# A change to a kernel

A Trainium2 kernel in Tile. Each change is traced through the code before it is run; then its result is given, and at the end why.

## The inputs

From the reference program:

~~~python
D_MODEL = 2048
BATCH = 1
SEQ = 512
DEPTH = 1
CHUNK = 64
EPS = 1e-6
MIN_FORGET = 1e-30
A_VAL = 128
A_KEY = 128
A_VW = D_MODEL // 2
A_HEADS = A_VW // A_VAL
A_KW = A_HEADS * A_KEY
B_WIDTH = D_MODEL // 2
B_WINDOWS = (2, 4, 8, 16)
B_GROUPS = len(B_WINDOWS)
B_GW = B_WIDTH // B_GROUPS
IN_SIZES = (A_KW, A_KW, A_VW, A_VW, B_WIDTH, B_WIDTH, D_MODEL, D_MODEL)
IN_COLS = sum(IN_SIZES)
IN_SPLITS = [int(v) for v in np.cumsum(IN_SIZES)[:-1]]
kernel_name = "hybrid_hgrn2_pool_gated_trunk"
_drawn_inputs = setup_inputs
def setup_inputs(seed: int = 0) -> dict:
    key = jax.random.key(seed)
    ks = jax.random.split(key, 16)
    nrm = jax.random.normal
    f32 = jnp.float32
    return {
        "x": nrm(ks[0], (BATCH, SEQ, D_MODEL), f32),
        "c": nrm(ks[1], (BATCH, D_MODEL), f32),
        "w_ada": nrm(ks[2], (DEPTH, D_MODEL, 3 * D_MODEL), f32) * (0.5 * D_MODEL ** -0.5),
        "b_ada": nrm(ks[3], (DEPTH, 3 * D_MODEL), f32) * 0.02,
        "norm_pre": 1.0 + 0.1 * nrm(ks[4], (DEPTH, D_MODEL), f32),
        "norm_post": 1.0 + 0.1 * nrm(ks[5], (DEPTH, D_MODEL), f32),
        "w_in": nrm(ks[6], (DEPTH, D_MODEL, IN_COLS), f32) * D_MODEL ** -0.5,
        "lower_bounds": nrm(ks[7], (DEPTH, A_KW), f32),
        "hgrn_norm": 1.0 + 0.1 * nrm(ks[8], (DEPTH, A_VW), f32),
        "pool_w": nrm(ks[9], (DEPTH, B_GROUPS, B_GW, B_GW), f32) * B_GW ** -0.5,
        "pool_scale": 1.0 + 0.1 * nrm(ks[10], (DEPTH, B_WIDTH), f32),
        "w_proj_a": nrm(ks[11], (DEPTH, A_VW, D_MODEL), f32) * A_VW ** -0.5,
        "w_proj_b": nrm(ks[12], (DEPTH, B_WIDTH, D_MODEL), f32) * B_WIDTH ** -0.5,
        "w_out": nrm(ks[13], (DEPTH, D_MODEL, D_MODEL), f32) * D_MODEL ** -0.5,
    }
def setup_inputs(seed=0):
    import zlib
    import numpy as np
    out = dict(_drawn_inputs(seed))
    spreads = {}
    factors = {}
    for name, (base, spread) in spreads.items():
        noise = np.random.default_rng([zlib.crc32(name.encode()), seed]).standard_normal(out[name].shape)
        drawn = base * np.exp(spread * noise) if base else spread * noise
        out[name] = __import__('jax').numpy.asarray(drawn.astype(out[name].dtype))
    for name, factor in factors.items():
        out[name] = (out[name] * factor).astype(out[name].dtype)
    return out
~~~

## The kernel

This version passes the check below.

~~~python
from contextlib import ExitStack, nullcontext
from itertools import cycle
import concourse.bass as bass
import concourse.tile as tile
from concourse import mybir
from concourse.masks import make_identity
from concourse._compat import with_exitstack
F32 = mybir.dt.float32
F32R = mybir.dt.float32r
I32 = mybir.dt.int32
AF = mybir.ActivationFunctionType
ALU = mybir.AluOpType
P = 128
D = 2048
S = 512
KT = D // P
TT = S // P
NH = 8
EPS = 1e-6
MIN_FORGET = 1e-30
CH = 64
LN_SPLIT = 2.0**50
D0, D1, D2, D3, D4, D5, D6 = 20, 10, 12, 10, 6, 5, 6
WINDOWS = (2, 4, 8, 16)
OFF_Q, OFF_F, OFF_V, OFF_ZA = 0, 1024, 2048, 3072
OFF_VB, OFF_ZB, OFF_GA, OFF_GB = 4096, 5120, 6144, 8192
@with_exitstack
def trunk(ctx, tc, x, c, w_ada, b_ada, norm_pre, norm_post, w_in, lower_bounds, hgrn_norm,
          pool_w, pool_scale, w_proj_a, w_proj_b, w_out, out):
    nc = tc.nc
    x, w_ada, w_in, out = x[0], w_ada[0], w_in[0], out[0]
    pool_w, w_proj_a, w_proj_b, w_out = pool_w[0], w_proj_a[0], w_proj_b[0], w_out[0]
    const = ctx.enter_context(tc.tile_pool(name="const", bufs=1))
    act = ctx.enter_context(tc.tile_pool(name="act", bufs=1))
    ring = ctx.enter_context(tc.tile_pool(name="ring", bufs=1))
    small = ctx.enter_context(tc.tile_pool(name="small", bufs=2))
    dram = ctx.enter_context(tc.tile_pool(name="dram", bufs=1, space=bass.MemoryType.DRAM))
    ps = ctx.enter_context(tc.tile_pool(name="ps", bufs=4, space=bass.MemoryType.PSUM))
    pg = ctx.enter_context(tc.tile_pool(name="pg", bufs=4, space=bass.MemoryType.PSUM))
    def t_h(name, dt=F32R):
        return act.tile([P, S], dt, tag="h", bufs=32, name=name)
    def t_s(name, dt=F32):
        return act.tile([P, S], dt, tag="s", bufs=32, name=name)
    def t_w(name, n=S, dt=F32):
        return act.tile([P, 528], dt, tag="w", bufs=10, name=name)[:, :n]
    def t_ps(name):
        return ps.tile([P, S], F32, tag="ps", name=name)
    def t_pg(name):
        return pg.tile([P, S], F32, tag="pg", name=name)
    last_load = [None]
    def load(dst, src):
        if last_load[0] is None:
            d = nc.sync.dma_start(dst, src)
        else:
            with tc.issue_after(last_load[0]):
                d = nc.sync.dma_start(dst, src)
        last_load[0] = ins_of(d)
    last_hi, last_w = [None], [None]
    turn = cycle((0, 1))
    def ins_of(d):
        return getattr(d, "ins", d)
    in_order, last_mm = [False], [None]
    def matmul(o, lhsT, rhs, start, stop):
        if in_order[0] and last_mm[0] is not None:
            with tc.issue_after(last_mm[0]):
                d = nc.tensor.matmul(o, lhsT, rhs, start=start, stop=stop)
        else:
            d = nc.tensor.matmul(o, lhsT, rhs, start=start, stop=stop)
        last_mm[0] = ins_of(d)
    def transpose(o, src):
        with tc.issue_after(last_mm[0]):
            last_mm[0] = ins_of(nc.tensor.transpose(o, src, ident))
    steps, wait, heads_done = [], [0], []
    def tick(n=1):
        wait[0] -= n
        while steps and wait[0] <= 0:
            try:
                wait[0] += next(steps[0])
            except StopIteration:
                steps.pop(0)
        if not steps:
            wait[0] = 0
    def finish_heads(n):
        while steps and len(heads_done) < n:
            tick(1)
    ident = const.tile([P, P], F32, name="ident")
    make_identity(nc, ident)
    ones = const.tile([P, P], F32, name="ones")
    nc.vector.memset(ones, 1.0)
    ones_v = const.tile([P, P], F32R, name="ones_v")
    nc.vector.tensor_scalar(ones_v, ones, 1.0 / P, None, op0=ALU.mult)
    eps_t = const.tile([P, 1], F32, name="eps_t")
    nc.vector.memset(eps_t, EPS)
    scan_mask = const.tile([P, S], F32, name="scan_mask")
    nc.vector.memset(scan_mask, 1.0)
    nc.vector.memset(scan_mask.rearrange("p (c t) -> p c t", t=CH)[:, :, 0:1], 0.0)
    inv_pos = const.tile([P, 16], F32, name="inv_pos")
    for i in range(16):
        nc.gpsimd.memset(inv_pos[:, i:i + 1], 1.0 / (i + 1))
    def band_mask(name, step, lo, hi, m, nb):
        t = const.tile([P, nb * m], F32, name=name)
        nc.gpsimd.memset(t, 1.0)
        v = t.rearrange("p (b r) -> p b r", r=m)
        nc.gpsimd.affine_select(out=v, in_=v, compare_op=ALU.is_ge, fill=0.0, base=-lo,
                                pattern=[[-step, nb], [0, m]], channel_multiplier=1)
        nc.gpsimd.affine_select(out=v, in_=v, compare_op=ALU.is_ge, fill=0.0, base=hi,
                                pattern=[[step, nb], [0, m]], channel_multiplier=-1)
        return t
    masks = {m: [band_mask(f"mask_{m}_{i}", 4 * m, i * m, i * m + m - 1, (3 - i) * m, P // (4 * m)) for i in range(3)]
             for m in (2, 8)}
    mask_pair = const.tile([P, P], F32, name="mask_pair")
    for i in range(2):
        nc.gpsimd.tensor_copy(mask_pair.rearrange("p (b two) -> p b two", two=2)[:, :, i], band_mask(f"mask_pair_{i}", 2, 0, i, 1, CH))
    vec_in = const.tile([96, P], F32, name="vec_in")
    R_C, R_NP, R_SH, R_SC, R_LB, R_HN, R_PS, NR = 0, 16, 32, 48, 64, 72, 80, 88
    for r0, r1, src in (
        (R_C, R_NP, c), (R_NP, R_SH, norm_pre), (R_SH, R_LB, b_ada[:, 0:2 * D]),
        (R_LB, R_HN, lower_bounds), (R_HN, R_PS, hgrn_norm), (R_PS, NR, pool_scale),
    ):
        nc.scalar.dma_start(vec_in[r0:r1, :], src.rearrange("o (r p) -> (o r) p", p=P))
    def w_piece(name, src, k0, nk, c0, n, eng=None):
        raw = ring.tile([P, nk, n], F32, tag="raw", bufs=4, name=f"{name}_raw")
        load(raw, src[k0 * P:(k0 + nk) * P, c0:c0 + n].rearrange("(k p) n -> p k n", p=P))
        hi = ring.tile([P, nk, n], F32R, tag="whi", bufs=4, name=f"{name}_hi")
        lo = ring.tile([P, nk, n], F32R, tag="wlo", bufs=4, name=f"{name}_lo")
        last_w[0] = ins_of(nc.scalar.copy(hi, raw))
        (eng or (nc.gpsimd if steps and next(turn) else nc.vector)).tensor_sub(lo, raw, hi.bitcast(F32))
        return hi, lo
    def split(name, src, alloc, eng=None):
        hi, lo = alloc(f"{name}_hi", F32R), alloc(f"{name}_lo", F32R)
        last_hi[0] = ins_of(nc.scalar.copy(hi, src))
        (eng or nc.vector).tensor_sub(lo, src, hi.bitcast(F32))
        return hi, lo
    def mm3(o, wh, wl, xh, xl, first, last):
        matmul(o, wh, xh, first, False)
        matmul(o, wh, xl, False, False)
        matmul(o, wl, xh, False, last)
        if in_order[0]:
            tick()
    vp = t_pg("vec_ps")
    nc.tensor.transpose(vp[:, :NR], vec_in[:NR, :], ident[:NR, :NR])
    vec = const.tile([P, NR], F32, name="vec")
    nc.vector.tensor_copy(vec, vp[:, :NR])
    c_act = const.tile([P, KT], F32, name="c_act")
    nc.scalar.activation(c_act, vec[:, R_C:R_NP], AF.Silu)
    lb_raw = vec[:, R_LB:R_HN]
    lb = const.tile([P, NH], F32, name="lb")
    oml = const.tile([P, NH], F32, name="oml")
    lb_e = const.tile([P, NH], F32, name="lb_e")
    lb_r = const.tile([P, NH], F32, name="lb_r")
    lb_m = const.tile([P, NH], F32, name="lb_m")
    nc.vector.tensor_copy(lb_m, lb_raw)
    nc.vector.tensor_sub(lb_e, lb_raw, lb_m)
    nc.scalar.activation(lb_e, lb_e, AF.Exp)
    nc.vector.reciprocal(lb_r, lb_e)
    nc.vector.tensor_mul(lb_e, lb_e, lb_r)
    nc.vector.tensor_sub(lb, lb_e, lb_e)
    nc.vector.tensor_scalar(oml, lb, -1.0, 1.0, op0=ALU.mult, op1=ALU.add)
    ada_acc = {}
    def ada_sum(k, k0, n, src):
        if k < 2:
            ada_acc[k0, k] = t_w(f"ada_acc_{k0}_{k}", n)
        acc = ada_acc[k0, k % 2]
        if k < 2:
            nc.vector.tensor_scalar(acc, src, c_act[:, k:k + 1], None, op0=ALU.mult)
        else:
            nc.vector.scalar_tensor_tensor(acc, src, c_act[:, k:k + 1], acc, op0=ALU.mult, op1=ALU.add)
        if k == KT - 1:
            nc.vector.tensor_add(acc, acc, ada_acc[k0, 0])
            ada_acc[k0] = acc
    def ada(k0, nk, rows=range(KT)):
        n = 2 * nk * P
        for k in rows:
            a = (t_h(f"ada_{k0}_{k}", F32) if k0 < 4 else t_s(f"ada_{k0}_{k}"))[:, :n]
            load(a.rearrange("p (s n) -> p s n", s=2),
                 w_ada[k * P:(k + 1) * P, 0:2 * D].rearrange("p (s n) -> p s n", s=2)[:, :, k0 * P:(k0 + nk) * P])
            ada_sum(k, k0, n, a)
    for kr in range(0, KT, 4):
        a0 = ring.tile([P, 4, 2, P], F32, tag="raw", bufs=4, name=f"ada_0_{kr}")
        for i in range(2):
            load(a0[:, :, i], w_ada[kr * P:(kr + 4) * P, i * D:i * D + P].rearrange("(r p) n -> p r n", p=P))
        for r in range(4):
            ada_sum(kr + r, 0, 2 * P, a0[:, r].rearrange("p s n -> p (s n)"))
    xq = [[t_s(f"x_{t}_{j}") for j in range(4)] for t in range(TT)]
    for t in range(TT):
        for j in range(4):
            load(xq[t][j], x[t * P:(t + 1) * P, j * S:(j + 1) * S])
    def rstd_of(ssum, n, tag, r):
        v = small.tile([P, 1], F32, tag=f"{tag}_v", name=f"{tag}_v")
        r0 = small.tile([P, 1], F32, tag=f"{tag}_r", name=f"{tag}_r")
        y = small.tile([P, 1], F32, tag=f"{tag}_y", name=f"{tag}_y")
        nc.vector.tensor_scalar(v, ssum, 1.0 / n, EPS, op0=ALU.mult, op1=ALU.add)
        nc.scalar.activation(r0, v, AF.Sqrt)
        nc.vector.reciprocal(r0, r0)
        nc.vector.scalar_tensor_tensor(y, r0, r0, v, op0=ALU.mult, op1=ALU.mult)
        nc.vector.tensor_scalar(y, y, -0.5, 1.5, op0=ALU.mult, op1=ALU.add)
        nc.vector.tensor_mul(r, r0, y)
    g_base = const.tile([P, KT], F32, name="g_base")
    nc.vector.scalar_tensor_tensor(g_base, vec[:, R_SC:R_LB], 1.0, vec[:, R_NP:R_SH], op0=ALU.add, op1=ALU.mult)
    warm = small.tile([P, 1], F32, tag="warm", name="warm")
    nc.scalar.activation(warm, lb_e[:, 0:1], AF.Sqrt)
    ssx = const.tile([P, TT, 4], F32, name="ssx")
    rx = const.tile([P, TT], F32, name="rx")
    diag = [const.tile([P, P], F32, name=f"diag_{t}") for t in range(TT)]
    with tc.high_priority():
        for t in range(TT):
            for j in range(4):
                junk = t_w(f"junk_{t}_{j}")
                nc.scalar.activation(junk, xq[t][j], AF.Square, accum_out=ssx[:, t, j:j + 1])
            s1 = small.tile([P, 1], F32, tag="s1", name=f"ssx_{t}")
            nc.vector.reduce_sum(s1, ssx[:, t], axis=mybir.AxisListType.X)
            rstd_of(s1, D, "rx", rx[:, t:t + 1])
            rx_done = nc.vector.tensor_scalar(diag[t], ident, rx[:, t:t + 1], None, op0=ALU.mult)
    hh, hl = [None] * KT, [None] * KT
    def make_h(k0, nk):
        acc = ada_acc[k0]
        mp = t_pg(f"mod_ps_{k0}")
        for i in range(2 * nk):
            nc.tensor.matmul(mp[:, i:i + 1], acc[:, i * P:(i + 1) * P], ones[:, 0:1], start=True, stop=True)
        sh = const.tile([P, nk], F32, name=f"sh_{k0}")
        g = const.tile([P, nk], F32, name=f"g_{k0}")
        for r in range(nk):
            k = k0 + r
            nc.scalar.activation(g[:, r:r + 1], mp[:, nk + r:nk + r + 1], AF.Identity,
                                 scale=vec[:, R_NP + k:R_NP + k + 1], bias=g_base[:, k:k + 1])
            nc.scalar.activation(sh[:, r:r + 1], mp[:, r:r + 1], AF.Identity, bias=vec[:, R_SH + k:R_SH + k + 1])
        for r in range(nk):
            k = k0 + r
            tp = t_pg(f"xT_{k}")
            for t in range(TT):
                o, xs = tp[:, t * P:(t + 1) * P], xq[t][k // 4][:, (k % 4) * P:(k % 4 + 1) * P]
                if k < 4:
                    nc.tensor.matmul(o, xs, diag[t], start=True, stop=True)
                else:
                    nc.tensor.transpose(o, xs, ident)
            hf = t_w(f"hf_{k}")
            nc.scalar.activation(hf, tp, AF.Identity, scale=g[:, r:r + 1], bias=sh[:, r:r + 1])
            hh[k], hl[k] = split(f"h_{k}", hf, t_h, nc.gpsimd)
    def cols(name, src, k0, nk, c0, xh, xl, outs, k_first, k_last, eng=None):
        cols_mm(w_piece(name, src, k0, nk, c0, P * len(outs), eng), k0, nk, xh, xl, outs, k_first, k_last)
    def cols_mm(w, k0, nk, xh, xl, outs, k_first, k_last):
        wh, wl = w
        for m, o in enumerate(outs):
            for r in range(nk):
                k = k0 + r
                mm3(o, wh[:, r, m * P:(m + 1) * P], wl[:, r, m * P:(m + 1) * P],
                    xh[k], xl[k], k == k_first, k == k_last)
    def proj2(name, src, nk, c0, xh, xl, outs):
        for k0 in range(0, nk, 4):
            cols(f"{name}_{k0}", src, k0, 4, c0, xh, xl, outs, 0, nk - 1)
    def in2(name, c0):
        outs = [t_ps(f"{name}_ps0"), t_ps(f"{name}_ps1")]
        proj2(name, w_in, KT, c0, hh, hl, outs)
        return outs
    a_raw, q_t, v_t = [None] * NH, [None] * NH, [[None] * TT for _ in range(2)]
    def evac_f(h, p):
        a_raw[h] = t_s(f"a_{h}")
        nc.scalar.copy(a_raw[h], p)
    def evac_q(h, p):
        q_t[h] = t_s(f"q_{h}")
        nc.scalar.activation(q_t[h], p, AF.Silu)
    def v_half(i):
        outs = [t_ps(f"v_{i}_ps{t}") for t in range(TT)]
        for k0 in range(0, KT, 2):
            wh, wl = w_piece(f"v_{i}_{k0}", w_in, k0, 2, OFF_V + i * S, S)
            for r in range(2):
                k = k0 + r
                for t in range(TT):
                    sl = slice(t * P, (t + 1) * P)
                    matmul(outs[t], hh[k][:, sl], wh[:, r], k == 0, False)
                    matmul(outs[t], hh[k][:, sl], wl[:, r], False, False)
                    matmul(outs[t], hl[k][:, sl], wh[:, r], False, k == KT - 1)
                    tick()
        for t in range(TT):
            v_t[i][t] = t_s(f"v_{i}_{t}")
            if t % 2:
                nc.scalar.copy(v_t[i][t], outs[t])
            else:
                nc.vector.tensor_copy(v_t[i][t], outs[t])
    y_dram = [dram.tile([NH, P, S], F32, name="ya_dram"), dram.tile([NH, P, S], F32, name="yb_dram")]
    sz_a = [None] * NH
    o_sb = [None] * NH
    def hgrn(h):
        lb_h, oml_h = lb[:, h:h + 1], oml[:, h:h + 1]
        sg = t_w(f"sg_{h}")
        nc.scalar.activation(sg, a_raw[h], AF.Sigmoid)
        kk = t_w(f"k_{h}")
        nc.scalar.activation(kk, a_raw[h], AF.Sigmoid, scale=-1.0)
        nc.vector.tensor_scalar(kk, kk, oml_h, None, op0=ALU.mult)
        nc.vector.tensor_scalar(sg, sg, oml_h, lb_h, op0=ALU.mult, op1=ALU.add)
        nc.vector.tensor_scalar(sg, sg, MIN_FORGET, None, op0=ALU.max)
        l1 = t_w(f"l1_{h}")
        nc.vector.tensor_scalar(l1, sg, 1.0 / LN_SPLIT, None, op0=ALU.min)
        nc.vector.tensor_scalar(sg, sg, 1.0 / LN_SPLIT, None, op0=ALU.max)
        nc.scalar.activation(l1, l1, AF.Ln, scale=LN_SPLIT)
        nc.scalar.activation(sg, sg, AF.Ln)
        nc.vector.tensor_add(l1, l1, sg)
        v2 = lambda t: t.rearrange("p (b two) -> p b two", two=2)
        kp, qp = t_w(f"kp_{h}"), t_w(f"qp_{h}")
        nc.scalar.activation(v2(kp)[:, :, 0], v2(l1)[:, :, 1], AF.Exp, scale=0.5)
        nc.scalar.activation(v2(kp)[:, :, 1], v2(l1)[:, :, 1], AF.Exp, scale=-0.5)
        q = q_t[h]
        nc.vector.tensor_mul(v2(qp)[:, :, 0], v2(q)[:, :, 0], v2(kp)[:, :, 1])
        nc.vector.tensor_mul(v2(qp)[:, :, 1], v2(q)[:, :, 1], v2(kp)[:, :, 0])
        nc.vector.tensor_mul(kp, kk, kp)
        L = sg
        nc.vector.tensor_tensor_scan(L, scan_mask, l1, 0.0, op0=ALU.mult, op1=ALU.add)
        sd = t_w(f"sd_{h}")
        nc.gpsimd.memset(sd, 0.0)
        sc = sd.rearrange("p (c t) -> p c t", c=TT)
        def quarter_operands(m):
            nb = P // (4 * m)
            E = t_w(f"E_{h}_{m}")
            Er, Lr = (t.rearrange("p (b r) -> p b r", r=m) for t in (E, L))
            nc.vector.tensor_sub(Er, Lr[:, :, m - 1:m].to_broadcast([P, S // m, m]), Lr)
            nc.scalar.activation(E, E, AF.Exp)
            nc.vector.tensor_mul(E, kk, E)
            qs = []
            for half in range(2):
                qt = t_w(f"qs_{h}_{m}_{half}", 384)
                sl = slice(half * 256, half * 256 + 256)
                Lv, qv = (t[:, sl].rearrange("p (c b n) -> p c b n", c=2, n=4 * m) for t in (L, q))
                dst = [qt.rearrange("p (c t) -> p c t", c=2)[:, :, c0:c0 + w * 32].rearrange("p c (b n) -> p c b n", n=w * m)
                       for c0, w in ((0, 3), (96, 2), (160, 1))]
                for i in range(3):
                    nc.vector.tensor_sub(dst[i], Lv[:, :, :, (i + 1) * m:],
                                         Lv[:, :, :, (i + 1) * m - 1:(i + 1) * m].to_broadcast([P, 2, nb, (3 - i) * m]))
                nc.scalar.activation(qt, qt, AF.Exp)
                for i in range(3):
                    nc.vector.tensor_mul(dst[i], qv[:, :, :, (i + 1) * m:], dst[i])
                qs.append(qt)
            return E, qs
        def quarter_scores(m, E, qs):
            nb = P // (4 * m)
            for half in range(2):
                o = t_pg(f"lv_{h}_{m}_{half}")[:, :384].rearrange("p (c t) -> p c t", c=2)
                for c in range(2):
                    cc = 2 * half + c
                    matmul(o[:, c], E[:, cc * P:(cc + 1) * P], qs[half][:, c * 192:(c + 1) * 192], True, True)
                sv = sc[:, 2 * half:2 * half + 2].rearrange("p c (b n) -> p c b n", n=4 * m)
                for i, (c0, w) in enumerate(((0, 3), (96, 2), (160, 1))):
                    nc.vector.copy_predicated(
                        sv[:, :, :, (i + 1) * m:],
                        masks[m][i].rearrange("p (b n) -> p b n", n=w * m).bitcast(I32).unsqueeze(1).to_broadcast([P, 2, nb, w * m]),
                        o[:, :, c0:c0 + w * 32].rearrange("p c (b n) -> p c b n", n=w * m))
        E2 = quarter_operands(2)
        yield D0
        po = t_pg(f"po_{h}")
        for cc in range(TT):
            sl = slice(cc * P, (cc + 1) * P)
            matmul(po[:, sl], kp[:, sl], qp[:, sl], True, True)
        nc.vector.copy_predicated(sc, mask_pair.bitcast(I32).unsqueeze(1).to_broadcast([P, TT, P]),
                                  po.rearrange("p (c t) -> p c t", c=TT))
        E8 = quarter_operands(8)
        yield D1
        quarter_scores(2, *E2)
        m = 32
        Lv, qv, kv = (t.rearrange("p (b two r) -> p b two r", two=2, r=m) for t in (L, q, kk))
        ref = Lv[:, :, 0, m - 1:m].to_broadcast([P, 8, m])
        E = t_w(f"E_{h}_{m}")
        Ev = E.rearrange("p (two b r) -> p two b r", two=2, r=m)
        nc.vector.tensor_sub(Ev[:, 0], ref, Lv[:, :, 0, :])
        nc.vector.tensor_sub(Ev[:, 1], Lv[:, :, 1, :], ref)
        nc.scalar.activation(E, E, AF.Exp)
        nc.vector.tensor_mul(Ev[:, 0], kv[:, :, 0, :], Ev[:, 0])
        nc.vector.tensor_mul(Ev[:, 1], qv[:, :, 1, :], Ev[:, 1])
        Lc = L.rearrange("p (c t) -> p c t", t=CH)
        T = Lc[:, :, CH - 1]
        R = t_w(f"R_{h}")
        nc.vector.tensor_sub(R.rearrange("p (c t) -> p c t", t=CH), Lc[:, :, CH - 1:CH].to_broadcast([P, 8, CH]), Lc)
        nc.scalar.activation(R, R, AF.Exp)
        G = small.tile([P, 2, 8], F32, tag="G", name=f"G_{h}")
        nc.gpsimd.memset(G, 0.0)
        T4 = T.rearrange("p (a b) -> p a b", b=4)
        G4 = G[:, 0].rearrange("p (a b) -> p a b", b=4)
        nc.gpsimd.tensor_copy(G4[:, :, 0], T4[:, :, 1])
        nc.gpsimd.tensor_copy(G4[:, :, 3], T4[:, :, 2])
        nc.gpsimd.tensor_copy(G[:, 1, 2:3], T[:, 3:4])
        nc.gpsimd.tensor_add(G[:, 1, 1:2], G[:, 1, 2:3], T[:, 2:3])
        nc.gpsimd.tensor_add(G[:, 1, 0:1], G[:, 1, 1:2], T[:, 1:2])
        nc.gpsimd.tensor_copy(G[:, 1, 5:6], T[:, 4:5])
        nc.gpsimd.tensor_add(G[:, 1, 6:7], G[:, 1, 5:6], T[:, 5:6])
        nc.gpsimd.tensor_add(G[:, 1, 7:8], G[:, 1, 6:7], T[:, 6:7])
        nc.scalar.activation(G, G, AF.Exp)
        A = t_w(f"A_{h}")
        nc.scalar.activation(A, L, AF.Exp)
        nc.vector.tensor_mul(A, q, A)
        nc.vector.tensor_mul(R, kk, R)
        yield D2
        quarter_scores(8, *E8)
        def scaled(dst, src, c0, g):
            nc.vector.tensor_mul(dst.rearrange("p (c t) -> p c t", t=CH),
                                 src[:, c0 * CH:c0 * CH + dst.shape[1]].rearrange("p (c t) -> p c t", t=CH),
                                 G[:, g, c0:c0 + dst.shape[1] // CH].unsqueeze(2).to_broadcast([P, dst.shape[1] // CH, CH]))
        X, Y = t_w(f"X_{h}"), t_w(f"Y_{h}")
        scaled(Y[:, 0:256], R, 0, 1)
        scaled(Y[:, 256:512], A, 4, 1)
        scaled(X[:, 0:128], R, 0, 0)
        scaled(X[:, 128:256], A, 2, 0)
        scaled(X[:, 256:384], R, 4, 0)
        scaled(X[:, 384:512], A, 6, 0)
        yield D3
        pair = t_pg(f"lv_{h}_32").rearrange("p (e c t) -> p e c t", e=2, c=TT)
        for cc in range(TT):
            sl = slice(cc * CH, (cc + 1) * CH)
            matmul(pair[:CH, 0, cc], E[:, sl], E[:, 256 + cc * CH:256 + (cc + 1) * CH], True, True)
            matmul(pair[:CH, 1, cc], R[:, cc * P:cc * P + CH], A[:, cc * P + CH:(cc + 1) * P], True, True)
        sv = sd.rearrange("p (c b two r) -> p c b two r", c=TT, two=2, r=m)
        for b in range(2):
            nc.vector.tensor_copy(sv[b * CH:b * CH + m, :, b, 1, :], pair[b * m:(b + 1) * m, 0, :, b * m:(b + 1) * m])
        nc.vector.tensor_copy(sc[:CH, :, CH:], pair[:CH, 1])
        far = t_pg(f"far_{h}")
        matmul(far[:, 0:128], X[:, 0:128], X[:, 128:256], True, True)
        matmul(far[:, 128:256], X[:, 256:384], X[:, 384:512], True, True)
        for i in range(2):
            transpose(far[:, 256 + i * P:256 + (i + 1) * P], Y[:, i * P:(i + 1) * P])
        so = t_w(f"so_{h}")
        nc.scalar.copy(so, far)
        yield D4
        V = [v_t[h // 4][t][:, (h % 4) * P:(h % 4 + 1) * P] for t in range(TT)]
        sp = t_pg(f"state_{h}")[:, :P]
        for i in range(2):
            matmul(sp, so[:, 256 + i * P:256 + (i + 1) * P], V[i], i == 0, i == 1)
        st = t_w(f"state_{h}_sb", P)
        nc.scalar.copy(st, sp)
        yield D5
        op = t_pg(f"o_{h}")
        matmul(op[:, 0:128], V[0], sd[:, 0:128], True, False)
        matmul(op[:, 128:256], V[0], so[:, 0:128], False, False)
        matmul(op[:, 128:256], V[1], sd[:, 128:256], False, False)
        matmul(op[:, 256:384], V[2], sd[:, 256:384], False, False)
        matmul(op[:, 384:512], V[2], so[:, 128:256], False, False)
        matmul(op[:, 384:512], V[3], sd[:, 384:512], False, False)
        matmul(op[:, 256:512], st, Y[:, 256:512], False, True)
        o = t_s(f"o_{h}")
        nc.scalar.copy(o, op)
        sq = t_w(f"sq_{h}")
        nc.scalar.activation(sq, op, AF.Square)
        sqh, sql = split(f"sq_{h}", sq, lambda name, dt: t_w(name, S, dt))
        yield D6
        ms = t_pg(f"ms_{h}")
        matmul(ms, ones_v, sqh, True, False)
        matmul(ms, ones_v, sql, False, True)
        nc.scalar.activation(sq, ms, AF.Sqrt, bias=eps_t)
        nc.vector.reciprocal(sq, sq)
        nc.vector.tensor_mul(o, o, sq)
        o_sb[h] = o
        heads_done.append(h)
    def gate_a(h, p):
        sz = t_w(f"sza_{h}")
        nc.scalar.activation(sz, p, AF.Silu)
        sz_a[h] = sz
    def finish_a(h):
        y = o_sb[h]
        nc.vector.scalar_tensor_tensor(y, y, vec[:, R_HN + h:R_HN + h + 1], sz_a[h], op0=ALU.mult, op1=ALU.mult)
        nc.gpsimd.dma_start(y_dram[0][h], y)
    pooled = [None] * NH
    def pool_tile(i, p):
        w = WINDOWS[i // 2]
        v = t_w(f"vb_{i}", 528)
        nc.vector.memset(v[:, 0:16], 0.0)
        nc.scalar.copy(v[:, 16:528], p)
        cur, n, lo = v, 1, 0
        while n < w:
            nxt = t_w(f"vb_{i}_{n}", 528)
            lo += n
            nc.vector.tensor_add(nxt[:, lo:528], cur[:, lo:528], cur[:, lo - n:528 - n])
            cur, n = nxt, 2 * n
        if w > 1:
            nc.vector.scalar_tensor_tensor(cur[:, 16:16 + w - 1], cur[:, 16:16 + w - 1], float(w),
                                           inv_pos[:, 0:w - 1], op0=ALU.mult, op1=ALU.mult)
        pl = t_w(f"pl_{i}")
        nc.vector.scalar_tensor_tensor(pl, cur[:, 16:528], 1.0 / w, v[:, 16:528], op0=ALU.mult, op1=ALU.subtract)
        pooled[i] = split(f"pl_{i}", pl, t_s)
    def pool_group(gi, zp):
        hi, lo = w_piece(f"pw_{gi}", pool_w[gi], 0, 2, 0, 256)
        for m in range(2):
            i = 2 * gi + m
            sz = t_w(f"szb_{i}")
            nc.scalar.activation(sz, zp[m], AF.Silu)
            mx = t_pg(f"mix_{i}")
            for k in range(2):
                ph, pl = pooled[2 * gi + k]
                mm3(mx, hi[:, k, m * P:(m + 1) * P], lo[:, k, m * P:(m + 1) * P], ph, pl, k == 0, k == 1)
            y = t_w(f"yb_{i}")
            nc.vector.scalar_tensor_tensor(y, mx, vec[:, R_PS + i:R_PS + i + 1], sz, op0=ALU.mult, op1=ALU.mult)
            nc.gpsimd.dma_start(y_dram[1][i], y)
    gate = [None] * 4
    def gate_rows(j, k):
        if k == 0:
            gate[j] = t_w(f"gate_{j}")
        t = t_w(f"gw_{j}_{k}")
        load(t, w_ada[k * P:(k + 1) * P, 2 * D + j * S:2 * D + (j + 1) * S])
        if k == 0:
            nc.vector.tensor_scalar(gate[j], t, c_act[:, 0:1], None, op0=ALU.mult)
        else:
            nc.vector.scalar_tensor_tensor(gate[j], t, c_act[:, k:k + 1], gate[j], op0=ALU.mult, op1=ALU.add)
    def gate_finish(j):
        acc = gate[j]
        br = t_w(f"bg_{j}")
        load(br[0:1, :], b_ada[:, 2 * D + j * S:2 * D + (j + 1) * S])
        nc.vector.tensor_add(acc[0:1, :], acc[0:1, :], br[0:1, :])
        np_b = t_w(f"npost_{j}")
        load(np_b, norm_post[:, j * S:(j + 1) * S].to_broadcast([P, S]))
        gp = t_pg(f"gate_ps_{j}")
        matmul(gp, ones, acc, True, True)
        nc.vector.tensor_mul(acc, gp, np_b)
    A = [(OFF_F, 4), (OFF_Q, 2)]
    B = [(OFF_F + S, 4), (OFF_Q + 256, 2)]
    gp = nc.gpsimd
    def banks(name):
        return [t_ps(f"{name}_{i}") for i in range(4)], [t_pg(f"{name}_{i}") for i in range(4, 6)]
    saved = {"A": [None] * 6, "B": [None] * 6}
    def w_part(name, k0, k1):
        return [w_piece(f"{name}_{k0}_{i}", w_in, k0, k1 + 1 - k0, c0, n * P, gp)
                for i, (c0, n) in enumerate({"A": A, "B": B}[name])]
    def mm_part(name, w, banks_, k0, k1, k_first, k_last):
        for i in range(2):
            cols_mm(w[i], k0, k1 + 1 - k0, hh, hl, banks_[i], k_first, k_last)
    def spill(name, banks_):
        for i, p in enumerate(banks_[0] + banks_[1]):
            if saved[name][i] is None:
                saved[name][i] = t_s(f"saved_{name}_{i}")
                nc.scalar.copy(saved[name][i], p)
            else:
                nc.vector.tensor_add(saved[name][i], p, saved[name][i])
    def x_scale(j):
        for t in range(TT):
            nc.scalar.activation(xq[t][j], xq[t][j], AF.Copy, scale=rx[:, t:t + 1])
    runs = [("A", (0, 0), (1, 2)), ("B", (0, 0), (1, 2), (3, 4)), ("A", (3, 4), (5, 6)), ("B", (5, 6), (7, 8)),
            ("A", (7, 8), (9, 10)), ("B", (9, 10), (11, 12)), ("A", (11, 12), (13, 14), (15, 15)), ("B", (13, 14), (15, 15))]
    chunks = [(r[0], k0, k1, r[1][0], r[-1][1]) for r in runs for k0, k1 in r[1:]]
    H0, H1 = range(KT // 2), range(KT // 2, KT)
    ada_at = {0: [(1, range(KT))], 1: [(3, H0)], 2: [(3, H1)], 3: [(5, H0)], 4: [(5, H1)], 5: [(7, H0)], 6: [(7, H1)],
              7: [(9, H0)], 8: [(9, H1)], 9: [(11, H0)], 10: [(11, H1)], 11: [(13, H0)], 12: [(13, H1)], 13: [(15, range(KT))]}
    h_at = {0: 0, 1: 1, 3: 3, 5: 5, 7: 7, 9: 9, 11: 11, 13: 13, 14: 15}
    scale_at = {2: 1, 5: 2, 9: 3}
    w_next = w_part("A", 0, 0)
    for n, (name, k0, k1, k_first, k_last) in enumerate(chunks):
        w, w_ins = w_next, last_w[0]
        for k, rows in ada_at.get(n, ()):
            with tc.issue_after(ins_of(rx_done)):
                ada(k, 1 if k == 15 else 2, rows)
        if n + 1 < len(chunks):
            w_next = w_part(*chunks[n + 1][:3])
        if n in h_at:
            with tc.issue_after(w_ins) if n > 1 else nullcontext():
                make_h(h_at[n], 1 if h_at[n] in (0, 15) else 2)
        if n in scale_at:
            with tc.issue_after(last_hi[0]):
                x_scale(scale_at[n])
        if k0 == k_first:
            p = banks(f"g0_{n}")
        mm_part(name, w, p, k0, k1, k_first, k_last)
        if k1 == k_last:
            spill(name, p)
    for i in range(4):
        a_raw[i], a_raw[4 + i] = saved["A"][i], saved["B"][i]
    for i in range(2):
        for n, q in ((i, saved["A"][4 + i]), (2 + i, saved["B"][4 + i])):
            q_t[n] = q
            nc.scalar.activation(q, q, AF.Silu)
    in_order[0] = True
    v_half(0)
    steps += [hgrn(h) for h in range(4)]
    for h in (4, 6):
        o2 = in2(f"q{h}", OFF_Q + h * P)
        evac_q(h, o2[0]); evac_q(h + 1, o2[1])
    v_half(1)
    steps += [hgrn(h) for h in range(4, NH)]
    for gi in range(4):
        o2 = in2(f"vb{gi}", OFF_VB + gi * 256)
        pool_tile(2 * gi, o2[0]); pool_tile(2 * gi + 1, o2[1])
        o2 = in2(f"zb{gi}", OFF_ZB + gi * 256)
        pool_group(gi, o2)
    for h in range(0, NH, 2):
        o2 = in2(f"za{h}", OFF_ZA + h * P)
        gate_a(h, o2[0]); gate_a(h + 1, o2[1])
        if h < 6:
            finish_heads(h + 2)
            finish_a(h); finish_a(h + 1)
    sig = [[None] * KT, [None] * KT]
    for b, off in ((0, OFF_GA), (1, OFF_GB)):
        for m in range(0, KT, 2):
            o2 = in2(f"g{b}_{m}", off + m * P)
            if (b, m) == (0, 2):
                finish_heads(NH)
                finish_a(6); finish_a(7)
            for n in range(4):
                i = (b * KT + m) * 2 + n
                gate_rows(i // KT, i % KT)
            if (m + 2) % 8 == 0:
                gate_finish((b * KT + m) // 8)
            for r in range(2):
                sig[b][m + r] = t_s(f"sig{b}_{m + r}")
                nc.scalar.activation(sig[b][m + r], o2[r], AF.Sigmoid)
    yh, yl = [[None] * NH, [None] * NH], [[None] * NH, [None] * NH]
    for b in range(2):
        for k in range(NH):
            y = t_w(f"y{b}_{k}")
            nc.gpsimd.dma_start(y, y_dram[b][k])
            yh[b][k], yl[b][k] = split(f"y{b}_{k}", y, t_h)
    mh, ml = [None] * KT, [None] * KT
    for m in range(0, KT, 2):
        pa = [t_ps(f"pa_{m}"), t_ps(f"pa_{m + 1}")]
        proj2(f"pa{m}", w_proj_a, NH, m * P, yh[0], yl[0], pa)
        pb = [t_pg(f"pb_{m}"), t_pg(f"pb_{m + 1}")]
        proj2(f"pb{m}", w_proj_b, NH, m * P, yh[1], yl[1], pb)
        for r in range(2):
            sa, sb = sig[0][m + r], sig[1][m + r]
            nc.vector.tensor_mul(sa, pa[r], sa)
            nc.vector.tensor_mul(sb, pb[r], sb)
            mg = t_w(f"mg_{m + r}")
            nc.vector.tensor_add(mg, sa, sb)
            mh[m + r], ml[m + r] = split(f"m_{m + r}", mg, t_s)
    og = [[None] * 4 for _ in range(TT)]
    xr = [[None] * 4 for _ in range(TT)]
    ss = [const.tile([P, 4], F32, name=f"ss_{t}") for t in range(TT)]
    def out_cols(j, split_k, done):
        alloc = t_ps if j % 2 == 0 else t_pg
        outs = [alloc(f"out_{j}_{t}") for t in range(TT)]
        def mm(t, k, r, w):
            sl = slice(t * P, (t + 1) * P)
            matmul(outs[t], mh[k][:, sl], w[0][:, r], k == 0, False)
            matmul(outs[t], mh[k][:, sl], w[1][:, r], False, False)
            matmul(outs[t], ml[k][:, sl], w[0][:, r], False, k == KT - 1)
        piece = lambda k: w_piece(f"wo_{j}_{k}", w_out, k, 2, j * S, S)
        for k in range(0, split_k, 2):
            w = piece(k)
            for t in range(TT):
                for r in range(2):
                    mm(t, k + r, r, w)
        rest = [(k, piece(k)) for k in range(split_k, KT, 2)]
        for t in range(TT):
            for k, w in rest:
                for r in range(2):
                    mm(t, k + r, r, w)
            junk = t_w(f"ojunk_{j}_{t}")
            nc.scalar.activation(junk, outs[t], AF.Square, accum_out=ss[t][:, j:j + 1])
            og[t][j] = t_h(f"og_{t}_{j}", F32)
            nc.vector.tensor_mul(og[t][j], outs[t], gate[j])
            done(t)
    def finish(t):
        s1 = small.tile([P, 1], F32, tag="s1", name=f"s1_{t}")
        nc.vector.reduce_sum(s1, ss[t], axis=mybir.AxisListType.X)
        ro = small.tile([P, 1], F32, tag="ro", name=f"ro_{t}")
        rstd_of(s1, D, "ro", ro)
        for j in range(4):
            if j == 0:
                nc.gpsimd.tensor_scalar(og[t][j], og[t][j], ro, 1.0, op0=ALU.mult, op1=ALU.mult)
                nc.gpsimd.tensor_add(og[t][j], og[t][j], xr[t][j])
            else:
                nc.vector.scalar_tensor_tensor(og[t][j], og[t][j], ro, xr[t][j], op0=ALU.mult, op1=ALU.add)
            nc.sync.dma_start(out[t * P:(t + 1) * P, j * S:(j + 1) * S], og[t][j])
    for j in range(3):
        out_cols(j, KT, lambda t: None)
    for t in range(TT):
        for j in range(4):
            xr[t][j] = t_h(f"xr_{t}_{j}", F32)
            nc.gpsimd.dma_start(xr[t][j], x[t * P:(t + 1) * P, j * S:(j + 1) * S])
    out_cols(3, KT // 2, finish)
_INS = ["x", "c", "w_ada", "b_ada", "norm_pre", "norm_post", "w_in", "lower_bounds", "hgrn_norm",
        "pool_w", "pool_scale", "w_proj_a", "w_proj_b", "w_out"]
_OUTS = [((1, 512, 2048), "float32")]
def kernel(**inputs):
    import numpy as _np
    import concourse.bacc as _bacc
    import concourse.tile as _tile
    from concourse import mybir as _mybir
    from concourse.bass_utils import run_bass_kernel_spmd as _run
    nc = _bacc.Bacc("TRN2", target_bir_lowering=False, num_devices=1)
    arrays, args = {}, []
    for name in _INS:
        a = _np.ascontiguousarray(inputs[name])
        arrays[f"in_{name}_dram"] = a
        args.append(nc.dram_tensor(f"in_{name}_dram", a.shape, _mybir.dt.from_np(a.dtype), kind="ExternalInput").ap())
    for i, (shape, dtype) in enumerate(_OUTS):
        dt = _mybir.dt.from_np(_np.dtype(dtype))
        args.append(nc.dram_tensor(f"out_{i}_dram", shape, dt, kind="ExternalOutput").ap())
    with _tile.TileContext(nc) as tc:
        trunk(tc, *args)
    r = _run(nc, [arrays], core_ids=[0])
    got = tuple(r.results[0][f"out_{i}_dram"] for i in range(len(_OUTS)))
    return got[0]
~~~

## The check

Each version is built for the chip and then run in the instruction-level simulator with its race detector on. The run must end, and the outputs must be finite and agree with the reference within bounds. A version can fail by a data race, a semaphore race, a deadlock, NaN or inf, wrong values, a read of memory that it has not written, or a refusal by the build. The simulator fills memory that was never written with NaN and refuses most reads of bytes that still belong to an earlier tile. Tile gives a tile its slot at its first write; tiles of one tag take their slots in the order in which the code first writes them, while other ready work may be reordered; a deadlock over slots is found when the kernel is built.

## Change 1, to the kernel above

~~~diff
--- before.py
+++ after.py
@@ -20,7 +20,9 @@
 MIN_FORGET = 1e-30
 CH = 64
 LN_SPLIT = 2.0**50
-D0, D1, D2, D3, D4, D5, D6 = 20, 10, 12, 10, 6, 5, 6
+ZA_AT = 2
+GATE_PER = 6
+D0, D1, D2, D3, D4, D5, D6 = 19, 10, 12, 10, 6, 5, 6
 WINDOWS = (2, 4, 8, 16)
 OFF_Q, OFF_F, OFF_V, OFF_ZA = 0, 1024, 2048, 3072
 OFF_VB, OFF_ZB, OFF_GA, OFF_GB = 4096, 5120, 6144, 8192
@@ -70,7 +72,7 @@
     def transpose(o, src):
         with tc.issue_after(last_mm[0]):
             last_mm[0] = ins_of(nc.tensor.transpose(o, src, ident))
-    steps, wait, heads_done = [], [0], []
+    steps, wait, heads_done, late = [], [0], [], []
     def tick(n=1):
         wait[0] -= n
         while steps and wait[0] <= 0:
@@ -214,9 +216,20 @@
     hh, hl = [None] * KT, [None] * KT
     def make_h(k0, nk):
         acc = ada_acc[k0]
+        def turned(k):
+            tp = t_pg(f"xT_{k}")
+            for t in range(TT):
+                o, xs = tp[:, t * P:(t + 1) * P], xq[t][k // 4][:, (k % 4) * P:(k % 4 + 1) * P]
+                if k < 4:
+                    nc.tensor.matmul(o, xs, diag[t], start=True, stop=True)
+                else:
+                    nc.tensor.transpose(o, xs, ident)
+            return tp
+        tp = turned(k0)
         mp = t_pg(f"mod_ps_{k0}")
-        for i in range(2 * nk):
-            nc.tensor.matmul(mp[:, i:i + 1], acc[:, i * P:(i + 1) * P], ones[:, 0:1], start=True, stop=True)
+        for r in range(nk):
+            for i in (nk + r, r):
+                nc.tensor.matmul(mp[:, i:i + 1], acc[:, i * P:(i + 1) * P], ones[:, 0:1], start=True, stop=True)
         sh = const.tile([P, nk], F32, name=f"sh_{k0}")
         g = const.tile([P, nk], F32, name=f"g_{k0}")
         for r in range(nk):
@@ -226,15 +239,10 @@
             nc.scalar.activation(sh[:, r:r + 1], mp[:, r:r + 1], AF.Identity, bias=vec[:, R_SH + k:R_SH + k + 1])
         for r in range(nk):
             k = k0 + r
-            tp = t_pg(f"xT_{k}")
-            for t in range(TT):
-                o, xs = tp[:, t * P:(t + 1) * P], xq[t][k // 4][:, (k % 4) * P:(k % 4 + 1) * P]
-                if k < 4:
-                    nc.tensor.matmul(o, xs, diag[t], start=True, stop=True)
-                else:
-                    nc.tensor.transpose(o, xs, ident)
             hf = t_w(f"hf_{k}")
             nc.scalar.activation(hf, tp, AF.Identity, scale=g[:, r:r + 1], bias=sh[:, r:r + 1])
+            if r + 1 < nk:
+                tp = turned(k + 1)
             hh[k], hl[k] = split(f"h_{k}", hf, t_h, nc.gpsimd)
     def cols(name, src, k0, nk, c0, xh, xl, outs, k_first, k_last, eng=None):
         cols_mm(w_piece(name, src, k0, nk, c0, P * len(outs), eng), k0, nk, xh, xl, outs, k_first, k_last)
@@ -344,6 +352,8 @@
                         masks[m][i].rearrange("p (b n) -> p b n", n=w * m).bitcast(I32).unsqueeze(1).to_broadcast([P, 2, nb, w * m]),
                         o[:, :, c0:c0 + w * 32].rearrange("p c (b n) -> p c b n", n=w * m))
         E2 = quarter_operands(2)
+        while late:
+            late.pop()()
         yield D0
         po = t_pg(f"po_{h}")
         for cc in range(TT):
@@ -442,10 +452,14 @@
         matmul(ms, ones_v, sqh, True, False)
         matmul(ms, ones_v, sql, False, True)
         nc.scalar.activation(sq, ms, AF.Sqrt, bias=eps_t)
-        nc.vector.reciprocal(sq, sq)
-        nc.vector.tensor_mul(o, o, sq)
-        o_sb[h] = o
-        heads_done.append(h)
+        def scale():
+            nc.vector.reciprocal(sq, sq)
+            nc.vector.tensor_mul(o, o, sq)
+            o_sb[h] = o
+            heads_done.append(h)
+        late.append(scale)
+        if h == NH - 1:
+            late.pop()()
     def gate_a(h, p):
         sz = t_w(f"sza_{h}")
         nc.scalar.activation(sz, p, AF.Silu)
@@ -503,8 +517,10 @@
         np_b = t_w(f"npost_{j}")
         load(np_b, norm_post[:, j * S:(j + 1) * S].to_broadcast([P, S]))
         gp = t_pg(f"gate_ps_{j}")
-        matmul(gp, ones, acc, True, True)
-        nc.vector.tensor_mul(acc, gp, np_b)
+        hi, lo = split(f"gate_{j}", acc, lambda name, dt: t_w(name, S, dt))
+        matmul(gp, ones_v, hi, True, False)
+        matmul(gp, ones_v, lo, False, True)
+        nc.vector.scalar_tensor_tensor(acc, gp, float(P), np_b, op0=ALU.mult, op1=ALU.mult)
     A = [(OFF_F, 4), (OFF_Q, 2)]
     B = [(OFF_F + S, 4), (OFF_Q + 256, 2)]
     gp = nc.gpsimd
@@ -573,24 +589,26 @@
         pool_tile(2 * gi, o2[0]); pool_tile(2 * gi + 1, o2[1])
         o2 = in2(f"zb{gi}", OFF_ZB + gi * 256)
         pool_group(gi, o2)
-    for h in range(0, NH, 2):
-        o2 = in2(f"za{h}", OFF_ZA + h * P)
-        gate_a(h, o2[0]); gate_a(h + 1, o2[1])
-        if h < 6:
-            finish_heads(h + 2)
-            finish_a(h); finish_a(h + 1)
     sig = [[None] * KT, [None] * KT]
     for b, off in ((0, OFF_GA), (1, OFF_GB)):
         for m in range(0, KT, 2):
+            if (b, m) == (0, ZA_AT):
+                for h in range(0, NH, 2):
+                    o2 = in2(f"za{h}", OFF_ZA + h * P)
+                    gate_a(h, o2[0]); gate_a(h + 1, o2[1])
+                    if h < 6:
+                        finish_heads(h + 2)
+                        finish_a(h); finish_a(h + 1)
             o2 = in2(f"g{b}_{m}", off + m * P)
-            if (b, m) == (0, 2):
+            if (b, m) == (0, ZA_AT + 2):
                 finish_heads(NH)
                 finish_a(6); finish_a(7)
-            for n in range(4):
-                i = (b * KT + m) * 2 + n
+            first = ZA_AT // 2 + 2
+            step = b * KT // 2 + m // 2 - first
+            for i in range(max(0, step * GATE_PER), min(4 * KT, (step + 1) * GATE_PER)):
                 gate_rows(i // KT, i % KT)
-            if (m + 2) % 8 == 0:
-                gate_finish((b * KT + m) // 8)
+                if i % KT == KT - 1:
+                    gate_finish(i // KT)
             for r in range(2):
                 sig[b][m + r] = t_s(f"sig{b}_{m + r}")
                 nc.scalar.activation(sig[b][m + r], o2[r], AF.Sigmoid)
~~~

### Trace

1. Hunks in order.
   - Constants `ZA_AT = 2` and `GATE_PER = 6`; D0 goes from 20 to 19.
   - A `late` list is added beside `steps`.
   - `make_h`: the first transposed tile (tag "pg") is written before `mod_ps`; the `mod_ps` columns are written in another order; the second `xT` is issued after `hf` has been read out.
   - `hgrn`: pending closures run after `quarter_operands(2)`. The last reciprocal and multiply on `sq` (tag "w") and `o` (tag "s") are deferred to the next head.
   - `gate_finish`: one fp32 matmul becomes two F32R matmuls, with two new "w" tiles and a factor P.
   - Main loop: the za block moves into g0 at m=2, `finish_a(6/7)` moves to m=4, and the gate rows get a new distribution.

2. `make_h`, banks. Tag "pg" has 4 slots. In a run, `banks` holds two of them, since `outs` is 4 "ps" and 2 "pg". `turned(k0)` takes the third and `mod_ps` the fourth. `mod_ps` is last read by the g/sh activations, which come before `hf`. `hf` is the last read of `tp`, and `turned(k + 1)` comes after it. The peak is 4. When `make_h` precedes `banks`, the previous run's `spill` is already in the code. No wait points forward.

3. `make_h`, values. For nk=2 the loop writes columns 2,0,3,1; for nk=1 it writes 1,0. Every column used is written. Each matmul has start=True. The Trainium skill's PSUM page says that this clears bits but not data, and no column is accumulated later, so earlier columns survive. All reads follow all four writes. `hf` for r reads the `tp` of k0+r: the first from `turned(k0)`, the second from `turned(k + 1)` with k=k0. The inner `tp` is local to `turned`. `x_scale(1)` at n=2 still precedes `make_h(3)`, which transposes k=4. Closed.

4. `late`, bookkeeping. Head 0 finds it empty. Head h appends `scale`, and head h+1 pops it at the end of its first section. Head 7 appends and pops its own at once, head 6's having gone in head 7's first section. Each closure holds its own generator's `sq`, `o` and `h`; the `o` in `quarter_scores` is a separate local. Does `finish_heads(n)` still end? It ticks while `steps` is non-empty, and the next head's first section supplies the append. `o_sb[h]` is set before `finish_a(h)` if the count is reached, which step 5 counts.

5. Tick counts. The delays now sum to 68. The first tick gives wait -1+19=18, so sections fall at 19, 29, 41, 51, 57, 62, 68, and head k starts at 68k for k above 0. Ticks supplied: q4 and q6 64, `v_half(1)` 64, four pool groups of 32+32+4=68. That is 400 in all. g0_0 reaches 432, za0 464, za2 496, za4 528, za6 560. `heads_done` reaches 6 at tick 408 (start of head 6), before 528. Head 7 ends at 544, before 560. So every `finish_heads` in the za loop returns at once, and so does the one at m=4.

6. "w" slots with `sq` held longer. In the first section of head h+1 the live tiles before the scan are old sq, sg, kk, l1, kp, qp: 6. After `l1` goes and sd, E and two qs come: sq, L, kk, kp, qp, sd, E, qs, qs = 9 of 10. Can a held tile of other code add to this? `szb_i` is held across two ticks per m in `pool_group`. Those ticks are 193 to 196, 57 to 60 within head 2's period, where only the state tile section falls. The other groups are 68 apart, so they meet the same phase. Even an overlap would make 10. Closed.

7. The tight spot is the E8 section. After the po matmuls kp and qp are free; live are L, kk, sd, E2, two qs, E8, two qs = 9. In head 7 it is written at 476+19=495, and at 496 come `sza_2` and `sza_3`: 11 tiles for 10 slots. Does that close a cycle? `sza_2` takes the tenth. `sza_3` waits. `finish_a(2)` needs only `sza_2`, `o_sb[2]` and `vec`, all available, and it releases `sza_2` without writing a new "w" tile. Besides, `quarter_scores(2)` at 505 needs only PSUM and `sd`. The za4 matmuls before it use "ps" slots other than the one `sza_3` has to drain, and their loads use ring tiles. Both exits exist.

8. Same question for `pool_tile`, at ticks 160, 228, 296, 364: 24 into heads 2, 3, 4 and 5, again with 9 live. `vb_i` takes the tenth; `vb_i_1` must wait. The zb matmuls run into the other two "ps" slots up to the section at 29, whose `quarter_scores(2)` frees three tiles. Then v, cur and nxt fit in four slots, even for w=16, and they precede the new E, R and A in code order. The second `vb` follows once the first pool tile is done. No cycle: nothing in `quarter_scores(2)` waits on a pool tile.

9. `sza_6`, `sza_7`: written at 560 after all heads, held through in2 of g0_2 and g0_4, and read at (0,4). No head tile competes. The DMA of `finish_a` to `y_dram` precedes the reload in code, and both are tracked tiles.

10. Gate rows. `first` = 3, step = 8b + m/2 - 3. (0,0) to (0,4) give steps -3 to -1, with upper bounds -12, -6, 0: empty. (0,6) gives 0..5, step 2 gives 12..17 with `gate_finish(0)` after i=15 and `gate[1]` then started at i=16. Step 10 (b=1, m=10) gives 60..63 and `gate_finish(3)`. Steps 11 and 12 are empty. All 64 rows are used once, and all four gates exist before `out_cols`.

11. `gate_finish` slots and legality. At j=3: four gates, npost, hi, lo = 7, br being released after its add. `hi` comes from a ScalarE copy and `lo` from a Vector subtract, the F32R producers used elsewhere; both matmul operands are F32R. `ones_v` is 1/128, exact, and `float(P)` = 128 restores the sum. `start` True then False, `stop` last, in one bank with the order chained. The final Vector op has one PSUM input, `gp`, and one SBUF input, within the skill's limit of one PSUM tensor. `acc` is overwritten only after hi and lo have read it; the tile history orders that.

12. "s" slots. At tick 432 `sig0_0` and `sig0_1` come early. Live: v 4, o up to 7, a and q of heads 6 and 7 at most 4, sig 2, leftover pooled 4 at most: 21 of 32. Later the 32 sigmas need all slots, but o_6 and o_7 are released at (0,4), long before. Closed. The gw loads on the chained sync queue now come after all head tiles in code order, so they can wait on no head that waits on them.

13. Weighing. Values, indices and operand rules hold. The riskiest new access is `sza_3` with nine head tiles live; it is closed by `finish_a(2)`, which releases `sza_2`, and by `quarter_scores(2, *E2)`. A residual risk is a slot deadlock through scheduler choices not visible here. The forecast is that the version passes.

Verdict before the run: it passes the check (chance of passing: 84 in 100).

### Result

The version passed the check.

## Why change 1 passed

A near version deadlocked:

~~~text
DeadlockException: Deadlock detected!
Tile gate_0_5101 (needed by I-5104, InstTensorScalarPtr from kernel.py::508) is waiting for a slot of tag 'w' of pool 'act' (bufs=10); all of that tag's slots are held by E_6_2_4963, E_6_8_5066, gw_0_0_5102, k_6_4942, qs_6_2_0_4967, qs_6_2_1_4975, qs_6_8_0_5070, qs_6_8_1_5078, sd_6_4961, sg_6_4940.
If the tiles on a line above must be live at the same time, raise bufs= for their tag or give some of them another tag.
  line 696, in kernel: with _tile.TileContext(nc) as tc:
~~~

From that version to this one:

~~~diff
--- before.py
+++ after.py
@@ -22,4 +22,5 @@
 LN_SPLIT = 2.0**50
 ZA_AT = 2
+GATE_PER = 6
 D0, D1, D2, D3, D4, D5, D6 = 19, 10, 12, 10, 6, 5, 6
 WINDOWS = (2, 4, 8, 16)
@@ -603,9 +604,10 @@
                 finish_heads(NH)
                 finish_a(6); finish_a(7)
-            for n in range(4):
-                i = (b * KT + m) * 2 + n
+            first = ZA_AT // 2 + 2
+            step = b * KT // 2 + m // 2 - first
+            for i in range(max(0, step * GATE_PER), min(4 * KT, (step + 1) * GATE_PER)):
                 gate_rows(i // KT, i % KT)
-            if (m + 2) % 8 == 0:
-                gate_finish((b * KT + m) // 8)
+                if i % KT == KT - 1:
+                    gate_finish(i // KT)
             for r in range(2):
                 sig[b][m + r] = t_s(f"sig{b}_{m + r}")
~~~

The easiest place to break was the gate rows, because the change moves the za block behind `g0_0`. Before the change, `g0_0` ended at tick 560 and the heads, at 69 ticks each, at 552. After it, `g0_0` ends at tick 432. Head 6 starts at 408, builds E8 at 427 and reaches `quarter_scores(2, *E2)` only at 437, so nine "w" tiles are live.

The near version called `gate_rows` there. The message shows those nine plus `gw_0_0_5102` filling 10 slots, while `gate_0_5101` waits. `gw_0_0` is released only by the op that first writes `gate_0`. The likely closing path: the load of `gw_0_1` waits for a "w" slot behind `gate_0`. The za weight loads follow it through `issue_after` in `load`. The za matmuls need those weights, and `quarter_scores`, which would release E2 and its two qs tiles, is chained behind them.

Here `first = ZA_AT // 2 + 2` is 3, so the ranges at (0,0), (0,2) and (0,4) are empty and row 0 comes at (0,6). The heads end at 544 and `finish_heads(NH)` stands at (0,4). In code order no head tile is live when a gw load takes its slot, so a gw load can wait only for tiles whose release does not depend on it. The deciding rule, slots handed out in first-write order, comes from the check's description and the message.

On a chip. No chip run of this version is shown, and a pass in the simulator leaves that open.

The trace in hindsight. The forecast was right. Step 10 (empty ranges up to (0,4)), with step 5's ticks and step 12's "they can wait on no head", decided it. The numbers recount: 68 ticks per head, 400 before `g0_0`, 432 after it, all 64 rows once. Step 13 ranked `sza_3` above the gw loads; step 7's exits hold because no "w" load stood in the chained queue at tick 496. The pass settles step 13's residual doubt about a slot deadlock for this build. Its "scheduler choices not visible here" was the only part resting on unseen behaviour.

To carry over. When a block that supplies ticks is moved behind code that takes slots of a tag shared with interleaved generators, recount which generator section is live at that point. Check whether a load into that tag stands in the chained load queue ahead of the weights which the releasing matmuls wait for.
